# A change to a kernel

A Trainium2 kernel in Tile for eight cores. Each change is traced through the code before it is run; then its result is given, and at the end why.

## The inputs

From the reference program:

~~~python
D_MODEL = 1024
BATCH = 1
SEQ = 1024
DEPTH = 1
CHUNK = 64
RNN_WIDTH = 1024
RNN_HEADS = 8
RNN_HEAD_DIM = RNN_WIDTH // RNN_HEADS
CONV_WIDTH = 4
LRU_C = 8.0
SGU_WIDTH = 1024
SGU_GROUPS = 8
SGU_GROUP_DIM = SGU_WIDTH // SGU_GROUPS
SGU_BLOCK = 2 * CHUNK
D_FF = 3 * D_MODEL
FFN_CONV_WIDTH = 3
N_BRANCHES = 2
N_MOD = 6
EPS = 1e-6
IN_COLS = 2 * RNN_WIDTH + 2 * SGU_WIDTH + N_BRANCHES * D_MODEL
kernel_name = "hybrid_rglru_sgu_convffn_block"
_drawn_inputs = setup_float32
def setup_float32(seed: int = 0) -> dict:
    key = jax.random.key(0)
    ks = jax.random.split(key, 26)
    def nrm(k, shape, scale):
        return jax.random.normal(k, shape, jnp.float32) * scale
    a_c = jax.random.uniform(ks[12], (DEPTH, RNN_WIDTH), jnp.float32, 0.9, 0.999)
    s = a_c ** (1.0 / LRU_C)
    lru_lambda = jnp.log(s) - jnp.log1p(-s)
    return {
        "x": nrm(ks[0], (BATCH, SEQ, D_MODEL), 1.0),
        "c": nrm(ks[1], (BATCH, D_MODEL), 1.0),
        "w_ada": nrm(ks[2], (DEPTH, D_MODEL, N_MOD * D_MODEL), D_MODEL ** -0.5),
        "b_ada": nrm(ks[3], (DEPTH, N_MOD * D_MODEL), 0.02),
        "norm_mix_g": 1.0 + nrm(ks[4], (DEPTH, D_MODEL), 0.05),
        "w_in": nrm(ks[5], (DEPTH, D_MODEL, IN_COLS), D_MODEL ** -0.5),
        "rnn_conv_w": nrm(ks[6], (DEPTH, CONV_WIDTH, RNN_WIDTH), CONV_WIDTH ** -0.5),
        "rnn_conv_b": nrm(ks[7], (DEPTH, RNN_WIDTH), 0.02),
        "lru_w_a": nrm(ks[8], (DEPTH, RNN_HEADS, RNN_HEAD_DIM, RNN_HEAD_DIM), RNN_HEAD_DIM ** -0.5),
        "lru_b_a": nrm(ks[9], (DEPTH, RNN_WIDTH), 0.02),
        "lru_w_x": nrm(ks[10], (DEPTH, RNN_HEADS, RNN_HEAD_DIM, RNN_HEAD_DIM), RNN_HEAD_DIM ** -0.5),
        "lru_b_x": nrm(ks[11], (DEPTH, RNN_WIDTH), 0.02),
        "lru_lambda": lru_lambda,
        "sgu_ln_g": 1.0 + nrm(ks[13], (DEPTH, SGU_WIDTH), 0.05),
        "sgu_ln_b": nrm(ks[14], (DEPTH, SGU_WIDTH), 0.02),
        "sgu_w_s": nrm(ks[15], (DEPTH, SGU_GROUPS, SGU_BLOCK, SGU_BLOCK), SGU_BLOCK ** -0.5),
        "sgu_b_s": 1.0 + nrm(ks[16], (DEPTH, SGU_GROUPS, SGU_BLOCK), 0.1),
        "w_branch_a": nrm(ks[17], (DEPTH, RNN_WIDTH, D_MODEL), RNN_WIDTH ** -0.5),
        "w_branch_b": nrm(ks[18], (DEPTH, SGU_WIDTH, D_MODEL), SGU_WIDTH ** -0.5),
        "w_out": nrm(ks[19], (DEPTH, D_MODEL, D_MODEL), D_MODEL ** -0.5),
        "norm_ffn_g": 1.0 + nrm(ks[20], (DEPTH, D_MODEL), 0.05),
        "w_up": nrm(ks[21], (DEPTH, D_MODEL, 2 * D_FF), D_MODEL ** -0.5),
        "ffn_conv_w": nrm(ks[22], (DEPTH, FFN_CONV_WIDTH, 2 * D_FF), FFN_CONV_WIDTH ** -0.5),
        "ffn_conv_b": nrm(ks[23], (DEPTH, 2 * D_FF), 0.02),
        "w_down": nrm(ks[24], (DEPTH, D_FF, D_MODEL), D_FF ** -0.5),
        "norm_final_g": 1.0 + nrm(ks[25], (D_MODEL,), 0.05),
    }
def setup_float32(seed=0):
    import zlib
    import numpy as np
    out = dict(_drawn_inputs(seed))
    spreads = {}
    factors = {'lru_b_a': 38.301,
     'lru_b_x': 8.0,
     'sgu_ln_g': 6.996,
     'sgu_ln_b': 28.588,
     'ffn_conv_b': 6.072,
     'rnn_conv_b': 3.577,
     'sgu_b_s': 3.564,
     'norm_ffn_g': 2.725}
    for name, (base, spread) in spreads.items():
        noise = np.random.default_rng([zlib.crc32(name.encode()), seed]).standard_normal(out[name].shape)
        drawn = base * np.exp(spread * noise) if base else spread * noise
        out[name] = __import__('jax').numpy.asarray(drawn.astype(out[name].dtype))
    for name, factor in factors.items():
        out[name] = (out[name] * factor).astype(out[name].dtype)
    return out
def setup_inputs():
    return {k: jnp.asarray(v).astype(jnp.bfloat16) for k, v in setup_float32(0).items()}
~~~

## The kernel

This version passes the check below. Parts that the changes do not touch are left out, as marked.

~~~python
from concourse import mybir, bass, masks
from concourse.libnrt import PhysicalAddress, get_dma_mask_from_physical, logical_to_physical_core_id
BF = mybir.dt.bfloat16
F32 = mybir.dt.float32
AF = mybir.ActivationFunctionType
OP = mybir.AluOpType
SH = ("core_a", "core_b", "hbm")
EPS = 1e-6
def input_shard_spec():
    return {
        "rnn_conv_w": (None, None, SH),
        "rnn_conv_b": (None, SH),
        "lru_w_a": (None, SH, None, None),
        "lru_b_a": (None, SH),
        "lru_w_x": (None, SH, None, None),
        "lru_b_x": (None, SH),
        "lru_lambda": (None, SH),
        "sgu_ln_g": (None, SH),
        "sgu_ln_b": (None, SH),
        "sgu_w_s": (None, SH, None, None),
        "sgu_b_s": (None, SH, None),
    }
def kernel(tc, ins, outs):
    nc = tc.nc
    V, S, G, T = nc.vector, nc.scalar, nc.gpsimd, nc.tensor
    out = outs[0]
    def bc(ap, shape):
        return ap.to_broadcast(shape)
    def dep(later, earlier, reason):
        tc.add_manual_dep(
            later.ins, earlier.ins.name,
            mybir.DependencyInfo(mybir.DependencyClass.Sync, mybir.DependencyReason.DATA), reason=reason)
    with tc.sbuf_pool(name="sb", bufs=1) as pool, tc.psum_pool(name="ps", bufs=1) as pp, \
            tc.manual_schedule():
        def tl(shape, dt=BF, name=None, tag=None, bufs=None):
            kw = {}
            if tag is not None:
                kw["tag"] = tag
            if bufs is not None:
                kw["bufs"] = bufs
            return pool.tile(shape, dt, name=name, **kw)
        cnt = [0]
        def ps(tag="mm", shape=(128, 512), bufs=None, dt=F32):
            bufs = {"mm": 5, "bb": 2, "sm": 1}[tag]
            cnt[0] += 1
            return pp.tile(list(shape), dt, name=f"p{cnt[0]}_{tag}", tag=tag, bufs=bufs)
        e0r = tl([128, 8, 2], F32, "e0r")
        e1r = tl([128, 8, 4], F32, "e1r")
        str_ = [tl([128, 8, 24], F32, f"str{w}") for w in range(2)]
        yar = [tl([128, 8, 64], BF, f"yar{w}") for w in range(2)]
        ubr = [tl([128, 8, 64], BF, f"ubr{w}") for w in range(2)]
        tgr = [tl([128, 8, 2, 64], BF, f"tgr{w}") for w in range(2)]
        H2 = [tl([128, 8, 8, 64], BF, f"H2{w}") for w in range(2)]
        acr = [[tl([128, 8, 64], BF, f"acr{w}{j}") for j in range(3)] for w in range(2)]
        shared = [e0r, e1r, *str_, *yar, *ubr, *tgr, *H2, *acr[0], *acr[1]]
        with tc.collective(replica_groups=[list(range(8))], shared_outs=[s[:] for s in shared], sems=27) as cc:
            si = [0]
            groups = {}
            def xch(dst, src, a2a, grp=None, n=1):
                st = groups.setdefault(grp, [None, 0, []]) if grp else [None, 0, []]
                if st[0] is None:
                    st[0] = cc.sems[si[0]]
                    si[0] += 1
                if a2a:
                    pat = dict(rearrange="R p S f -> S p R f")
                else:
                    pat = dict(repeat="R p f -> S p R f")
                st[1] += cc.remote_dma_broadcast_einops(dst, src, remote_sem=st[0], **pat)
                st[2].append(dst)
                if len(st[2]) == n:
                    cc.wait_inc(st[0], st[1], acquire=st[2])
                return cc.last_trigger
            inflight = []
            def load(dst, src, nbytes, lim=1100000):
                d_ = nc.sync.dma_start(out=dst, in_=src)
                tot = nbytes
                for e, nb in reversed(inflight):
                    tot += nb
                    if tot > lim:
                        dep(d_, e, "bounded load depth")
                        break
                inflight.append((d_, nbytes))
                return d_
            X = ins["x"][0]
            wada = ins["w_ada"][0].rearrange("(k p) c -> p k c", p=128)
# ... lines 86 to 102 left out
            S.dma_start(out=rowsL[8:9, :], in_=ins["lru_lambda"][:, :])
            pid = nc.sync.partition_id()
            for w in range(2):
                load(xo[w * 64:(w + 1) * 64, :], xo_src[w, bass.ds(pid * 64, 64), :], 131072)
            ada1 = tl([128, 8, 256], BF, "ada1", tag="ada", bufs=2)
            for hh in range(2):
                load(ada1[:, 4 * hh:4 * hh + 4, :], wada[:, 4 * hh:4 * hh + 4, bass.ds(pid * 256, 256)], 262144,
                     lim=2000000)
            nc.sync.dma_start(out=rowsE[0:8, :], in_=ins["norm_mix_g"][0].rearrange("(a p) -> a p", p=128))
            nc.sync.dma_start(out=rowsE[8:10, :], in_=bada[bass.ds(pid * 2, 2), :])
            w_sec = {}
            winT = tl([128, 6144], BF, "winT", tag="win")
            def load_sec(nm, base, width):
                o = {"xr": 0, "zv": 1024, "gr": 2048, "zu": 3072, "g": 4096}[nm]
                w_sec[nm] = winT[:, o:o + 8 * width].rearrange("p (k c) -> p k c", k=8)
                return [load(w_sec[nm][:, 4 * h:4 * h + 4, :], win[:, 4 * h:4 * h + 4, bass.ds(pid * width + base, width)],
                             256000) for h in range(2)]
            load_sec("xr", 0, 128)
            first_w = load_sec("zv", 3072, 128)[0]
            nc.sync.dma_start(out=lwa[:], in_=ins["lru_w_a"][0, 0])
            nc.sync.dma_start(out=lwx[:], in_=ins["lru_w_x"][0, 0])
            nc.sync.dma_start(out=ws[:], in_=ins["sgu_w_s"][0, 0])
            gr_w = load_sec("gr", 1024, 128)[1]
            load_sec("g", 4096, 256)
            second_w = load_sec("zu", 2048, 128)[0]
            nc.sync.dma_start(out=rowsC[0:8, :], in_=ins["norm_ffn_g"][0].rearrange("(a p) -> a p", p=128))
            nc.sync.dma_start(out=rowsC[8:16, :], in_=ins["norm_final_g"][:].rearrange("(a p) -> a p", p=128))
            nc.sync.dma_start(out=rowsC[16:20, :], in_=bada[bass.ds(pid * 4 + 16, 4), :])
            nc.sync.dma_start(out=fcr[0:3], in_=fcw[:, :, bass.ds(pid * 384, 384)])
            nc.sync.dma_start(out=fcr[3:4], in_=fcb[:, :, bass.ds(pid * 384, 384)])
            def load_big(src, nm, tag):
                wt = tl([128, 8, 1024], BF, nm, tag=tag)
                s = src.rearrange("(k p) c -> p k c", p=128)
                for i in range(8):
                    load(wt[:, i, :], s[:, i, :], 262144)
                return wt
            wB = load_big(ins["w_branch_b"][0], "wB", "wb")
            wA = load_big(ins["w_branch_a"][0], "wA", "wa")
# ... lines 141 to 149 left out
            wu = tl([128, 8, 2, 384], BF, "wu")
            for kk in range(4):
                for s_ in range(2):
                    load(wu[:, 2 * kk:2 * kk + 2, s_, :], wup[:, 2 * kk:2 * kk + 2, s_, bass.ds(pid * 384, 384)],
                         200000)
            ones = tl([128, 512], BF, "ones")
            V.memset(ones[:], 1.0)
            identf = tl([128, 128], F32, "identf")
            masks.make_identity(nc, identf[:])
# ... lines 159 to 163 left out
            V.memset(mhalf[:], -0.5)
            epst = tl([128, 1], F32, "epst")
            V.memset(epst[:], EPS)
            dmy = tl([128, 2], F32, "dmy")
            V.memset(dmy[:], 0.5)
            for i, nm in enumerate(["rnn_conv_b", "lru_b_a", "lru_b_x"]):
                G.dma_start(out=rowsA[4 + i:5 + i, :], in_=ins[nm][:, :])
            G.dma_start(out=rowsA[0:4, :], in_=ins["rnn_conv_w"][0])
            def warm(n):
                p = ps("mm")
                for _ in range(n):
                    T.matmul(p[:], ones[:, 0:128], ones[:], start=True, stop=True)
            S.activation(dmy[:, 1:2], dmy[:, 0:1], AF.Gelu_apprx_tanh)
            warm(4)
            pL = ps("sm", bufs=2, dt=BF, shape=(128, 32))
            T.transpose(pL[:, 0:9], rowsL[:], ident[0:9, 0:9])
            colL = tl([128, 9], F32, "colL")
# ... lines 181 to 190 left out
            def own_rstd(w):
                b = slice(64 * w, 64 * w + 64)
                V.scalar_tensor_tensor(sqj[b, 0:512], xo[b, 0:512], 1.0 / 1024, xo[b, 0:512], OP.mult, OP.mult,
                                       accum_out=ssq[b, 0:1])
                S.activation(sqj[b, 512:1024], xo[b, 512:1024], AF.Square, scale=1.0 / 32, accum_out=ssq[b, 1:2])
                V.scalar_tensor_tensor(ssq[b, 0:1], ssq[b, 0:1], EPS, ssq[b, 1:2], OP.add, OP.add)
                G.tensor_tensor(ssq[b, 0:1], ssq[b, 0:1], mhalf[b, 0:1], OP.pow)
            def own_dg(w):
                b = slice(64 * w, 64 * w + 64)
                V.tensor_scalar(dg[b, :], ident[b, 64 * w:64 * w + 64], ssq[b, 0:1], None, OP.mult)
            own_rstd(0)
            own_dg(0)
            def ada_mm(wt, psum, n, col0):
                for q in range(n):
                    for k in range(8):
                        T.matmul(psum[:, col0 + q:col0 + q + 1], wt[:, k, q * 128:(q + 1) * 128], cact[:, k:k + 1],
                                 start=(k == 0), stop=(k == 7))
            e0s = tl([128, 2], F32, "e0s")
            xn = [tl([128, 8, 64], BF, f"xn{w}", tag="xn", bufs=2) for w in range(2)]
            def own_t(w):
                pn = [ps(t, shape=(128, 128 * n)) for t, n in (("bb", 1), ("mm", 1), ("mm", 2))]
                for k in range(8):
                    i = min(k // 2, 2)
                    T.matmul(pn[i][:, (k - 2 * i) * 64:(k - 2 * i + 1) * 64],
                             xo[64 * w:64 * w + 64, k * 128:(k + 1) * 128],
                             dg[64 * w:64 * w + 64, :], start=True, stop=True)
                return pn
            def own_ev(w, pn):
                r = [p_[:].rearrange("p (a b) -> p a b", b=64) for p_ in pn]
                S.activation(xn[w][:, 0:2, :], r[0], AF.Copy)
                if w == 1:
                    S.activation(xn[w][:, 2:4, :], r[1], AF.Copy)
                else:
                    V.tensor_copy(xn[w][:, 2:4, :], r[1])
                return S.activation(xn[w][:, 4:8, :], r[2], AF.Copy)
            def own_send(w, parts, after=None):
                for i_, (k0, k1) in enumerate(parts):
                    t_ = xch(H2[w][:, :, k0:k1, :].rearrange("p r k t -> p r (k t)"),
                             xn[w][:, k0:k1, :].rearrange("p k t -> p (k t)"), False,
                             *(("n1", 2) if w else ()))
                    if i_ == 0 and after is not None:
                        dep(t_, after, "loads first")
            own_ev(0, own_t(0))
            own_send(0, ((0, 2),))
            pm1 = ps("sm", bufs=2, shape=(128, 8))
            pA = ps("mm", dt=BF, shape=(128, 32))
# ... lines 237 to 243 left out
            pX = ps("bb", dt=BF, shape=(128, 1024), bufs=2)
# ... lines 245 to 260 left out
            hTs = {}
            def modulate(w, k, eng):
                h_ = tl([128, 512], BF, f"hT{w}{k}", tag=f"hT{k}", bufs=2)
                src = H2[w][:, :, k, :]
                dst = h_[:].rearrange("p (r t) -> p r t", t=64)
                if eng is S:
                    S.activation(dst, src, AF.Identity, bias=B1[:, k:k + 1], scale=A1[:, k:k + 1])
                else:
                    eng.tensor_scalar(dst, src, A1[:, k:k + 1], B1[:, k:k + 1], OP.mult, OP.add)
                hTs.setdefault(w, {})[k] = h_
            def sec_mm(w, nm, c0=0):
                p = ps("mm")
                for k in range(8):
                    T.matmul(p[:], w_sec[nm][:, k, c0:c0 + 128], hTs[w][k][:], start=(k == 0), stop=(k == 7))
                return p
# ... lines 276 to 278 left out
            def rnn_halo():
                V.tensor_scalar(hh[:], hx[:], cw[0], None, OP.mult)
                V.scalar_tensor_tensor(hh[:, 0:2], hx[:, 1:3], cw[1], hh[:, 0:2], OP.mult, OP.add)
                V.scalar_tensor_tensor(hh[:, 0:1], hx[:, 2:3], cw[2], hh[:, 0:1], OP.mult, OP.add)
            def rnn_mm(w):
                p = sec_mm(w, "xr")
                c1 = tl([128, 512], BF, f"c1{w}", tag="c1")
                S.activation(c1[:], p[:], AF.Identity, bias=cb, scale=cw[3])
                st8[w]["px"], st8[w]["c1"] = p, c1
            def rnn_cv(w):
                p, c1 = st8[w]["px"], st8[w]["c1"]
                xc = tl([128, 512], BF, f"xc{w}", tag="xc")
                if w == 1:
                    V.tensor_tensor(c1[:, 0:3], c1[:, 0:3], hh[:], OP.add)
                V.scalar_tensor_tensor(c1[:, 1:512], p[:, 0:511], cw[2], c1[:, 1:512], OP.mult, OP.add)
                V.scalar_tensor_tensor(c1[:, 2:512], p[:, 0:510], cw[1], c1[:, 2:512], OP.mult, OP.add)
                V.scalar_tensor_tensor(xc[:, 3:512], p[:, 0:509], cw[0], c1[:, 3:512], OP.mult, OP.add)
                V.tensor_copy(xc[:, 0:3], c1[:, 0:3])
                if w == 0:
                    V.tensor_copy(hx[:], p[:, 509:512])
                st8[w]["xc"] = xc
            def zv_mm(w):
                p = ps("mm")
                hT = hTs[w]
                for kh in range(2):
                    for t in range(4):
                        for k in range(4 * kh, 4 * kh + 4):
                            T.matmul(p[:, t * 128:(t + 1) * 128], hT[k][:, t * 128:(t + 1) * 128],
                                     w_sec["zv"][:, k, :], start=(t == 0 and k == 0), stop=(k == 7),
                                     skip_group_check=True)
                v = tl([128, 4, 128], BF, f"v{w}", tag="v", bufs=2)
                S.activation(v[:].rearrange("p a b -> p (a b)"), p[:], AF.Gelu_apprx_tanh)
                st8[w]["v"] = v
            def zv_stats(w):
                v = st8[w]["v"]
                st = tl([128, 24], F32, f"st{w}", tag="st", bufs=2)
                for t in range(4):
                    V.bn_stats(st[:, t * 6:(t + 1) * 6], v[:, t, :])
                xch(str_[w][:], st[:], False)
# ... lines 318 to 320 left out
                pr = ps("mm")
                T.matmul(pr[:], lwa[:], xc[:], start=True, stop=True)
                pi = ps("mm")
# ... lines 324 to 332 left out
            def rnn_exp(w):
                tr = st8[w]["tr"]
                S.activation(tr[:], tr[:], AF.Exp, bias=sp4[:], scale=sp4[:])
            def rnn_act(w):
                d = st8[w]
                tr, t_ = d["tr"], d["t_"]
                S.activation(t_[:], t_[:], AF.Sqrt, scale=0.25)
            def rnn_c1(w):
                d = st8[w]
                V.scalar_tensor_tensor(d["t_"][:], d["tr"][:], 1.0, d["t_"][:], OP.add, OP.mult)
                V.tensor_tensor(d["t_"][:], d["t_"][:], d["ti"][:], OP.mult)
            def rnn_c2(w):
                d = st8[w]
                h = tl([128, 512], F32, f"h{w}", tag="h")
                init = 0.0 if w == 0 else hcar[:]
                V.tensor_tensor_scan(h[:], d["tr"][:], d["t_"][:], init, OP.mult, OP.add)
                d["h"] = h
            def rnn_c3(w):
                d = st8[w]
                h = d["h"]
                yg = tl([128, 8, 64], BF, f"yg{w}", tag="yg", bufs=1)
                (G, V)[w].tensor_tensor(yg[:].rearrange("p a b -> p (a b)"), h[:], d["gr"][:], OP.mult)
                xch(yar[w][:], yg[:], True, f"b{w}", 3 - w)
                if w == 0:
                    V.tensor_copy(hcar[:], h[:, 511:512])
            def sec(w, nm, c0=0, key=None):
                st8[w]["p" + (key or nm)] = sec_mm(w, nm, c0)
            def gelu_of(w, nm):
                g = tl([128, 512], BF, f"{nm}_{w}", tag=f"gl{nm}", bufs=2)
                S.activation(g[:], st8[w]["p" + nm][:], AF.Gelu_apprx_tanh)
                st8[w][nm] = g
            def gate_mm(w, b):
                sec(w, "g", b * 128, f"g{b}")
            def gate_act(w, b):
                if b == 0:
                    st8[w]["tg"] = tl([128, 8, 2, 64], BF, f"tg{w}", tag="tg", bufs=1)
                tg = st8[w]["tg"]
                p = st8[w][f"pg{b}"]
                S.activation(tg[:, :, b, :], p[:].rearrange("p (s f) -> p s f", f=64), AF.Tanh, scale=0.5)
                if b == 1:
                    xch(tgr[w][:].rearrange("p s b f -> p s (b f)"), tg[:].rearrange("p s b f -> p s (b f)"), True,
                        f"b{w}", 3 - w)
            def sgu_norm1(w):
                mv = tl([128, 4, 2], F32, f"mv{w}", tag="mv")
                rs = tl([128, 4], F32, f"rs{w}", tag="rs")
                for t in range(4):
                    V.bn_aggr(mv[:, t, :], str_[w][:, :, t * 6:(t + 1) * 6])
                V.tensor_scalar(rs[:], mv[:, :, 1], EPS, None, OP.add)
                G.tensor_tensor(rs[:], rs[:], mhalf[:], OP.pow)
                st8[w]["mv"], st8[w]["rs"] = mv, rs
            def sgu_norm2(w):
                v, mv, rs = st8[w]["v"], st8[w]["mv"], st8[w]["rs"]
                for t in range(4):
                    G.tensor_scalar(v[:, t, :], v[:, t, :], mv[:, t, 0:1], rs[:, t:t + 1], OP.subtract, OP.mult)
            def mix_mm(w):
                v = st8[w]["v"]
                p = ps("mm")
                for t in range(4):
                    T.matmul(p[:, t * 128:(t + 1) * 128], v[:, t, :], wsT[:], start=True, stop=True)
                st8[w]["pmix"] = p
            def mix_ev(w):
                p = st8[w]["pmix"]
                sg = tl([128, 512], BF, f"sg{w}", tag="sg")
                V.scalar_tensor_tensor(sg[:].rearrange("p (a b) -> p a b", b=128),
                                       p[:].rearrange("p (a b) -> p a b", b=128), lng,
                                       bc(Cb[:, None, :], [128, 4, 128]), OP.mult, OP.add)
                ub = tl([128, 8, 64], BF, f"ub{w}", tag="ub", bufs=1)
                V.tensor_tensor(ub[:].rearrange("p a b -> p (a b)"), sg[:], st8[w]["zu"][:], OP.mult)
                xch(ubr[w][:], ub[:], True, *((f"b{w}", 3) if w == 0 else ()))
            for k, e_ in enumerate((V, V, V, G, V, V, V, V)):
                modulate(0, k, e_)
            own_dg(1)
            for i, nm in enumerate(["sgu_ln_g", "sgu_ln_b"]):
                G.dma_start(out=rowsB[i:1 + i, :], in_=ins[nm][:, :])
            G.dma_start(out=bsr[:], in_=ins["sgu_b_s"][0])
# ... lines 408 to 411 left out
            V.tensor_scalar(sp4[:], sp[:], -4.0, None, OP.mult)
            pP = ps("sm", dt=BF, shape=(128, 16))
            T.transpose(pP[:, 0:7], rowsA[:], ident[0:7, 0:7])
            colA = tl([128, 10], F32, "colA")
# ... lines 416 to 433 left out
            rnn_exp(0)
            pW = ps("sm", dt=BF, shape=(128, 136))
            T.transpose(pW[:, 0:128], ws[:], ident[:])
            T.transpose(pW[:, 128:130], rowsB[:], ident[0:2, 0:2])
# ... lines 438 to 440 left out
            gate_mm(0, 0)
            pC = ps("sm", bufs=2, shape=(128, 256))
            T.matmul(pC[:, 0:128], ones[:, 0:128], wsT[:], start=True, stop=True)
            T.matmul(pC[:, 128:256], ones[0:1, 0:128], bsr[:], start=True, stop=True)
            Cb = tl([128, 128], F32, "Cb")
            V.tensor_copy(Cb[:], pC[:, 128:256])
            V.scalar_tensor_tensor(Cb[:], pC[:, 0:128], lnb, Cb[:], OP.mult, OP.add)
            for k, e_ in enumerate((G, G, G, G, V, V, V, V)):
                modulate(1, k, e_)
            gate_act(0, 0)
# ... lines 451 to 453 left out
            sgu_norm2(0)
            rnn_act(0)
            rnn_c1(0)
            sec(0, "zu")
            pD = ps("sm", bufs=2, dt=BF, shape=(128, 64))
            T.transpose(pD[:, 0:20], rowsC[:], ident[0:20, 0:20])
            for i in range(6):
                T.transpose(pD[:, 20 + 4 * i:24 + 4 * i], fcr[:, i // 3, (i % 3) * 128:(i % 3 + 1) * 128],
                            ident[0:4, 0:4])
            colC = tl([128, 44], F32, "colC")
            V.tensor_copy(colC[:], pD[:, 0:44])
            gelu_of(0, "zu")
            rnn_mm(1)
            mix_mm(0)
            rnn_c2(0)
            rnn_c3(0)
            mix_ev(0)
            rnn_cv(1)
            zv_mm(1)
            zv_stats(1)
            sec(1, "gr")
            gelu_of(1, "gr")
            rnn_b(1)
            rnn_exp(1)
            rnn_act(1)
            sec(1, "zu")
            gelu_of(1, "zu")
            x2 = [tl([128, 8, 64], F32, f"x2{w}") for w in range(2)]
            r64 = lambda a: a.rearrange("p (a b) -> p a b", b=64)
            f3 = lambda a: a.rearrange("p a b c -> p (a b) c")
            def ws_half(p, wt, rhs, h, ms=range(4)):
                for m in ms:
                    for k in range(8):
                        T.matmul(p[:, m * 64:(m + 1) * 64], wt[:, k, (4 * h + m) * 128:(4 * h + m + 1) * 128],
                                 rhs[:, k, :], start=(k == 0), stop=(k == 7))
            mp = {}
            hs = (slice(0, 4), slice(4, 8))
            def branch_mm(w, b, halves=(0, 1), ms=range(4)):
                for h in halves:
                    if ms[0] == 0:
                        p = ps(("bb", "mm")[h], shape=(128, 256))
                        mp[(w, b, h)] = r64(p[:])
                        mp[(w, b, h, "p")] = p
                    ws_half(mp[(w, b, h, "p")], (wA, wB)[b], (yar, ubr)[b][w], h, ms)
            mpart = {}
            def m_mul(w, b, i, last=False):
                if i == 0:
                    mpart[(w, b)] = tl([128, 8, 64], F32, f"m{b}{w}", tag="F", bufs=3)
                    if last:
                        mp[w] = tl([128, 8, 64], BF, f"mm{w}", tag="m", bufs=2)
                tg = f3(tgr[w][:, 4 * b:4 * b + 4])
                V.scalar_tensor_tensor(mpart[(w, b)][:, hs[i], :], tg[:, hs[i], :], 1.0, mp[(w, b, i)], OP.add, OP.mult)
            def m_add(w, b, i):
                V.tensor_tensor(mp[w][:, hs[i], :], mpart[(w, b)][:, hs[i], :], mpart[(w, 1 - b)][:, hs[i], :], OP.add)
            def merge(w, b, last):
                for i in range(2):
                    m_mul(w, b, i, last)
                    if last:
                        m_add(w, b, i)
            def outproj(w):
                po = [ps(t, shape=(128, 256)) for t in ("bb", "mm")]
                for ph in ((0, 0), (0, 1), (1, 0), (1, 1)):
                    kh, mh = ph
                    for m in range(4):
                        for k in range(4 * kh, 4 * kh + 4):
                            T.matmul(po[mh][:, m * 64:(m + 1) * 64],
                                     wO[:, k, (4 * mh + m) * 128:(4 * mh + m + 1) * 128], mp[w][:, k, :],
                                     start=(m == 0 and k == 0), stop=(k == 7), skip_group_check=True)
                mp[(w, "o")] = po
            def addres(dst, po, gate, res, sq, nm):
                for i, h in enumerate(hs):
                    t1 = tl([128, 4, 64], F32, f"{nm}{i}", tag="H", bufs=2)
                    V.tensor_tensor(t1[:], r64(po[i][:]), bc(gate[:, h, None], [128, 4, 64]), OP.mult)
                    V.tensor_tensor(dst[:, h, :], t1[:], res[:, h, :], OP.add)
                    S.activation(sq[:, h, :], dst[:, h, :], AF.Square)
            def resid(w):
                sq = tl([128, 8, 64], BF, f"sq{w}", tag="sq", bufs=2)
                addres(x2[w], mp[(w, "o")], hg1, xoT[:, :, w, :], sq, f"bt{w}")
                mp[(w, "sq")] = sq
            def ymul(w):
                y = tl([128, 8, 64], F32, f"y{w}", tag="F", bufs=3)
                V.tensor_tensor(y[:], x2[w][:], bc(A2[:, :, None], [128, 8, 64]), OP.mult)
                mp[(w, "y")] = y
            def ssum(w):
                p = ps("sm", bufs=2, shape=(128, 64))
                for k in range(8):
                    T.matmul(p[:], ones[:, 0:128], mp[(w, "sq")][:, k, :], start=(k == 0), stop=(k == 7))
                rb = tl([128, 64], F32, f"rb{w}", tag="rb", bufs=2)
                S.activation(rb[:], p[:], AF.Sqrt, bias=epst[:], scale=1.0 / 1024)
                V.reciprocal(rb[:], rb[:])
                mp[(w, "rb")] = rb
                mp[(w, "h2")] = tl([128, 8, 64], BF, f"h2{w}", tag="h2", bufs=1)
            def h2_mul(w, h):
                y = mp[(w, "y")]
                V.tensor_tensor(y[:, h, :], y[:, h, :], bc(mp[(w, "rb")][:, None, :], [128, 4, 64]), OP.mult)
            def h2_add(w, h):
                h2 = mp[(w, "h2")]
                for k in range(h.start, h.stop):
                    op = S.activation(h2[:, k, :], mp[(w, "y")][:, k, :], AF.Identity, bias=B2[:, k:k + 1])
                xch(H2[w][:, :, h, :].rearrange("p r k t -> p r (k t)"),
                    h2[:, h, :].rearrange("p k t -> p (k t)"), False, *(("h1", 2) if w else ()))
                return op
            def h2_(w):
                for h in hs:
                    h2_mul(w, h)
                    h2_add(w, h)
# ... lines 560 to 564 left out
            B2 = tl([128, 8], F32, "B2")
            g2 = tl([128, 8], F32, "g2")
            r4 = lambda a: a.rearrange("p (a b) -> p a b", b=4)
            branch_mm(0, 0)
            merge(0, 1, False)
            merge(0, 0, True)
            pm2 = ps("sm", bufs=2, shape=(128, 8))
            for hh in range(2):
                ada_mm(ada2[hh], pm2, 2, 2 * hh)
            e1s = tl([128, 4], F32, "e1s")
            V.scalar_tensor_tensor(e1s[:], pm2[:, 0:4], 0.5, colC[:, 16:20], OP.mult, OP.add)
            xch(e1r[:], e1s[:], False)
            gate_mm(1, 0)
            gate_act(1, 0)
# ... lines 579 to 584 left out
            gate_act(1, 1)
            S.activation(dmy[:, 1:2], dmy[:, 0:1], AF.Sqrt)
            V.tensor_scalar(r4(hg1[:]), e1r[:, 0:2, :], 0.5, None, OP.mult)
            V.tensor_copy(r4(B2[:]), e1r[:, 2:4, :])
            V.scalar_tensor_tensor(r4(A2[:]), e1r[:, 4:6, :], 1.0, r4(colC[:, 0:8]), OP.add, OP.mult)
            V.tensor_copy(r4(g2[:]), e1r[:, 6:8, :])
            outproj(0)
            resid(0)
# ... lines 593 to 599 left out
            branch_mm(1, 0)
            h2_mul(0, hs[0])
            h2_add(0, hs[0])
            h2_mul(0, hs[1])
            h2_op = h2_add(0, hs[1])
            m_mul(1, 0, 0, True)
            m_add(1, 0, 0)
            m_mul(1, 0, 1)
            m_add(1, 0, 1)
            outproj(1)
            resid(1)
            wD = [None] * 3
            def load_down(j, tag):
                wt = tl([128, 8, 1024], BF, f"wD{j}", tag=tag)
                s = ins["w_down"][0].rearrange("(r j p) c -> j p r c", j=3, p=128)
                for i in range(8):
                    d_ = load(wt[:, i, :], s[j, :, i, :], 262144)
                    if i == j == 0:
                        dep(d_, h2_op, "exchange first")
                wD[j] = wt
            load_down(0, "wa")
            load_down(1, "wb")
            load_down(2, "wo")
            halo = [None] * 6
            zbs, cvs = {}, {}
            cc4 = lambda i, t: colC[:, 20 + 4 * i + t:21 + 4 * i + t]
            def up_mm(w, j, s_):
                i = s_ * 3 + j
                n = 6 * w + 2 * j + s_
                p = ps("mm")
                for k in range(8):
                    T.matmul(p[:], wu[:, k, s_, j * 128:(j + 1) * 128], H2[w][:, :, k, :],
                             start=(k == 0), stop=(k == 7))
                a = tl([128, 512], BF, f"fa{w}{i}", tag=["c1", "xc", "ti", "fa"][n % 4])
                S.activation(a[:], p[:], AF.Identity, bias=cc4(i, 3), scale=cc4(i, 2))
                zbs[(w, i)] = (p, a)
            def up_cv(w, j, s_):
                i = s_ * 3 + j
                p, a = zbs[(w, i)]
                if w == 1:
                    V.scalar_tensor_tensor(a[:, 0:1], halo[i][:, 1:2], cc4(i, 1), a[:, 0:1], OP.mult, OP.add)
                    V.scalar_tensor_tensor(a[:, 0:2], halo[i][:], cc4(i, 0), a[:, 0:2], OP.mult, OP.add)
                V.scalar_tensor_tensor(a[:, 1:512], p[:, 0:511], cc4(i, 1), a[:, 1:512], OP.mult, OP.add)
                V.scalar_tensor_tensor(a[:, 2:512], p[:, 0:510], cc4(i, 0), a[:, 2:512], OP.mult, OP.add)
                if w == 0:
                    halo[i] = tl([128, 2], F32, f"halo{i}")
                    V.tensor_copy(halo[i][:], p[:, 510:512])
                cvs[(w, i)] = a
            def up_gelu(w, j):
                g = tl([128, 512], BF, f"fg{w}{j}", tag=["sg", "fg"][(3 * w + j) % 2])
                S.activation(g[:], cvs[(w, j)][:], AF.Gelu_apprx_tanh)
                cvs[(w, j, "g")] = g
            def up_mul(w, j):
                ac = tl([128, 8, 64], BF, f"ac{w}{j}", tag="ac", bufs=3)
                V.tensor_tensor(ac[:].rearrange("p a b -> p (a b)"), cvs[(w, j, "g")][:], cvs[(w, 3 + j)][:], OP.mult)
                xch(acr[w][j][:], ac[:], True)
            def phaseC(w, j):
                up_mm(w, j, 0)
                up_cv(w, j, 0)
                up_mm(w, j, 1)
                up_gelu(w, j)
                up_cv(w, j, 1)
                up_mul(w, j)
            def down(p, w, j):
                nm = 8 // len(p)
                for m in range(8):
                    for k in range(8):
                        T.matmul(p[m // nm][:, (m % nm) * 64:(m % nm + 1) * 64],
                                 wD[j][:, k, m * 128:(m + 1) * 128], acr[w][j][:, k, :],
                                 start=(j == 0 and m % nm == 0 and k == 0), stop=(j == 2 and k == 7),
                                 skip_group_check=True)
            late = []
            xz = [tl([128, 8, 64, 2], BF, f"xz{w}") for w in range(2)]
            f2 = lambda a: a.rearrange("p a b -> p (a b)")
            def final_a(w, p):
                sq = tl([128, 8, 64, 2], BF, f"fsq{w}", tag="fsq", bufs=1)
                n, nm = len(p), 8 // len(p)
                for i in range(n):
                    h = slice(nm * i, nm * i + nm)
                    hf = (nm * i) // 4
                    x3 = xz[w][:, h, :, hf]
                    if w == 1 and i == n - 1:
                        for m in range(nm):
                            V.scalar_tensor_tensor(xz[w][:, nm * i + m, :, hf], p[i][:, m * 64:(m + 1) * 64],
                                                   g2[:, nm * i + m:nm * i + m + 1], x2[w][:, nm * i + m, :],
                                                   OP.mult, OP.add)
                        S.activation(sq[:, h, :, 0], x3, AF.Square)
                        V.tensor_tensor(sq[:, h, :, 1], x3, x3, OP.mult)
                    else:
                        t1 = tl([128, nm, 64], F32, f"ft{w}{i}", tag="H", bufs=2)
                        V.tensor_tensor(t1[:], r64(p[i][:]), bc(g2[:, h, None], [128, nm, 64]), OP.mult)
                        V.tensor_tensor(x3, t1[:], x2[w][:, h, :], OP.add)
                        for d in range(2):
                            S.activation(sq[:, h, :, d], x3, AF.Square)
                return sq
            def final_b(w, sq):
                pt = [ps("mm", shape=(128, 256)) for _ in range(2)]
                p2 = ps("sm", bufs=2, shape=(128, 8))
                for ks in (range(6), range(6, 8)):
                    for k in ks:
                        hf, kk = k // 4, k % 4
                        T.matmul(pt[kk // 2][:, (kk % 2) * 128:(kk % 2 + 1) * 128], f2(xz[w][:, k]),
                                 dgF[:, k, :], start=(kk % 2 == 0 and hf == 0), stop=(hf == 1),
                                 skip_group_check=True)
                    for k in ks:
                        T.matmul(p2[:, 0:1], f2(sq[:, k]), ones[:, 0:1], start=(k == 0), stop=(k == 7))
                rv = tl([128, 1], F32, f"frv{w}", tag="frv", bufs=2)
                S.activation(rv[:], p2[:, 0:1], AF.Sqrt, bias=epst[:], scale=1.0 / 1024)
                V.reciprocal(rv[:], rv[:])
                o = tl([128, 512], BF, f"o{w}", tag="o", bufs=1)
                S.activation(o[:, 0:256], pt[0][:], AF.Copy, scale=rv[:])
                V.tensor_scalar(o[:, 256:512], pt[1][:], rv[:], None, OP.mult)
                fr = H2[w][:].rearrange("p r k t -> p r (k t)")
                grps = (((1, 8),),) if w == 0 else (((4, 5),), ((5, 6), (1, 2)), ((2, 3),), ((6, 7), (3, 4)), ((7, 8),))
                sems = cc.sems[si[0]:si[0] + len(grps)]
                si[0] += len(grps)
                for arm in tc.SwitchCoreId([mybir.EngineType.Pool], n=256):
                    rank = arm.logical % 8
                    phys = [logical_to_physical_core_id(arm.logical - rank + r, arm.node_id_4, trn_type="TRN2")
                            for r in range(8)]
                    mask = [get_dma_mask_from_physical(p_, phys[0]) for p_ in phys]
                    pa = PhysicalAddress.from_phys(phys[0])
                    for sem, grp in zip(sems, grps):
                        if rank == 0:
                            cc.wait_inc(sem, sum(bin(mask[r]).count("1") for r0, r1 in grp for r in range(r0, r1)),
                                        acquire=[fr[:, r0:r1, :] for r0, r1 in grp])
                        elif any(r0 <= rank < r1 for r0, r1 in grp):
                            cc.remote_dma(fr[:, rank, :], o[:], remote_sem=sem, pid=pa.pnc,
                                          routing_id=pa.rid, dma_engine_mask=mask[rank])
                for n_, (r0, r1) in enumerate(((0, 1), *(g_ for grp in grps for g_ in grp))):
                    dst = out[0, w * 512 + r0 * 64:w * 512 + r1 * 64, :].rearrange("(r i) (h c) -> (i h) r c", i=64, h=2)
                    src = o[:, None, :] if r0 == 0 else fr[:, r0:r1, :]
                    eng = (nc.sync, nc.scalar)[w * (n_ % 2)]
                    if w == 1 and r0:
                        late.append((eng, dst, src))
                    else:
                        eng.dma_start(out=dst, in_=src)
            up_mm(0, 0, 0)
            ssum(1)
            S.activation(dmy[:, 1:2], dmy[:, 0:1], AF.Gelu_apprx_tanh)
            ymul(1)
            up_cv(0, 0, 0)
            up_mm(0, 0, 1)
            h2_(1)
            up_gelu(0, 0)
            up_cv(0, 0, 1)
            up_mul(0, 0)
            dgF = tl([128, 8, 128], BF, "dgF")
            for w in range(2):
                G.memset(xz[w][:], 0.0)
            for k in range(8):
                G.tensor_scalar(dgF[:, k, :], ident[:], colC[:, 8 + k:9 + k], None, OP.mult)
            phaseC(0, 1)
            phaseC(0, 2)
            phaseC(1, 0)
            phaseC(1, 1)
            pd0 = [ps(t, shape=(128, 256)) for t in ("bb", "mm")]
            down(pd0, 0, 0)
            phaseC(1, 2)
            down(pd0, 0, 1)
            down(pd0, 0, 2)
            f0 = final_a(0, pd0)
            pd1 = [ps(t, shape=(128, 128)) for t in ("bb", "mm", "mm", "bb")]
            down(pd1, 1, 0)
            final_b(0, f0)
            down(pd1, 1, 1)
            down(pd1, 1, 2)
            f1 = final_a(1, pd1)
            final_b(1, f1)
        for eng, dst, src in late:
            eng.dma_start(out=dst, in_=src)
~~~

## The check

Each version is built for the chip and then run in the instruction-level simulator with its race detector on. The run must end, and the outputs must be finite and agree with the reference within bounds. A version can fail by a data race, a semaphore race, a deadlock, NaN or inf, wrong values, a read of memory that it has not written, or a refusal by the build. The simulator fills memory that was never written with NaN and refuses most reads of bytes that still belong to an earlier tile. Tile gives a tile its slot at its first write; tiles of one tag take their slots in the order in which the code first writes them, while other ready work may be reordered; a deadlock over slots is found when the kernel is built.

## Change 1, to the kernel above

~~~diff
--- before.py
+++ after.py
@@ -50,10 +50,13 @@
         yar = [tl([128, 8, 64], BF, f"yar{w}") for w in range(2)]
         ubr = [tl([128, 8, 64], BF, f"ubr{w}") for w in range(2)]
         tgr = [tl([128, 8, 2, 64], BF, f"tgr{w}") for w in range(2)]
-        H2 = [tl([128, 8, 8, 64], BF, f"H2{w}") for w in range(2)]
-        acr = [[tl([128, 8, 64], BF, f"acr{w}{j}") for j in range(3)] for w in range(2)]
-        shared = [e0r, e1r, *str_, *yar, *ubr, *tgr, *H2, *acr[0], *acr[1]]
-        with tc.collective(replica_groups=[list(range(8))], shared_outs=[s[:] for s in shared], sems=27) as cc:
+        Ht = tl([128, 2, 8, 8, 64], BF, "Ht")
+        H2 = [Ht[:, w] for w in range(2)]
+        acX = [tl([128, 8, 128], BF, f"acX{j}") for j in range(3)]
+        frA = Ht[0:80].rearrange("p w r k t -> p (w r k t)").rearrange("p (r c) -> p r c", c=1024)
+        frB = tl([96, 8, 512], BF, "frB")
+        shared = [e0r, e1r, *str_, *yar, *ubr, *tgr, Ht, *acX, frB]
+        with tc.collective(replica_groups=[list(range(8))], shared_outs=[s[:] for s in shared], sems=29) as cc:
             si = [0]
             groups = {}
             def xch(dst, src, a2a, grp=None, n=1):
@@ -478,7 +481,8 @@
             rnn_act(1)
             sec(1, "zu")
             gelu_of(1, "zu")
-            x2 = [tl([128, 8, 64], F32, f"x2{w}") for w in range(2)]
+            x2t = tl([128, 8, 128], F32, "x2t")
+            x2 = [x2t[:, :, 64 * w:64 * w + 64] for w in range(2)]
             r64 = lambda a: a.rearrange("p (a b) -> p a b", b=64)
             f3 = lambda a: a.rearrange("p a b c -> p (a b) c")
             def ws_half(p, wt, rhs, h, ms=range(4)):
@@ -652,7 +656,7 @@
             def up_mul(w, j):
                 ac = tl([128, 8, 64], BF, f"ac{w}{j}", tag="ac", bufs=3)
                 V.tensor_tensor(ac[:].rearrange("p a b -> p (a b)"), cvs[(w, j, "g")][:], cvs[(w, 3 + j)][:], OP.mult)
-                xch(acr[w][j][:], ac[:], True)
+                xch(acX[j][:, :, 64 * w:64 * w + 64], ac[:], True)
             def phaseC(w, j):
                 up_mm(w, j, 0)
                 up_cv(w, j, 0)
@@ -660,57 +664,24 @@
                 up_gelu(w, j)
                 up_cv(w, j, 1)
                 up_mul(w, j)
-            def down(p, w, j):
-                nm = 8 // len(p)
+            def down(p, t0, t1, j):
+                nm, n = 8 // len(p), t1 - t0
                 for m in range(8):
                     for k in range(8):
-                        T.matmul(p[m // nm][:, (m % nm) * 64:(m % nm + 1) * 64],
-                                 wD[j][:, k, m * 128:(m + 1) * 128], acr[w][j][:, k, :],
+                        T.matmul(p[m // nm][:, (m % nm) * n:(m % nm + 1) * n],
+                                 wD[j][:, k, m * 128:(m + 1) * 128], acX[j][:, k, t0:t1],
                                  start=(j == 0 and m % nm == 0 and k == 0), stop=(j == 2 and k == 7),
                                  skip_group_check=True)
             late = []
-            xz = [tl([128, 8, 64, 2], BF, f"xz{w}") for w in range(2)]
             f2 = lambda a: a.rearrange("p a b -> p (a b)")
-            def final_a(w, p):
-                sq = tl([128, 8, 64, 2], BF, f"fsq{w}", tag="fsq", bufs=1)
-                n, nm = len(p), 8 // len(p)
-                for i in range(n):
-                    h = slice(nm * i, nm * i + nm)
-                    hf = (nm * i) // 4
-                    x3 = xz[w][:, h, :, hf]
-                    if w == 1 and i == n - 1:
-                        for m in range(nm):
-                            V.scalar_tensor_tensor(xz[w][:, nm * i + m, :, hf], p[i][:, m * 64:(m + 1) * 64],
-                                                   g2[:, nm * i + m:nm * i + m + 1], x2[w][:, nm * i + m, :],
-                                                   OP.mult, OP.add)
-                        S.activation(sq[:, h, :, 0], x3, AF.Square)
-                        V.tensor_tensor(sq[:, h, :, 1], x3, x3, OP.mult)
-                    else:
-                        t1 = tl([128, nm, 64], F32, f"ft{w}{i}", tag="H", bufs=2)
-                        V.tensor_tensor(t1[:], r64(p[i][:]), bc(g2[:, h, None], [128, nm, 64]), OP.mult)
-                        V.tensor_tensor(x3, t1[:], x2[w][:, h, :], OP.add)
-                        for d in range(2):
-                            S.activation(sq[:, h, :, d], x3, AF.Square)
-                return sq
-            def final_b(w, sq):
-                pt = [ps("mm", shape=(128, 256)) for _ in range(2)]
-                p2 = ps("sm", bufs=2, shape=(128, 8))
-                for ks in (range(6), range(6, 8)):
-                    for k in ks:
-                        hf, kk = k // 4, k % 4
-                        T.matmul(pt[kk // 2][:, (kk % 2) * 128:(kk % 2 + 1) * 128], f2(xz[w][:, k]),
-                                 dgF[:, k, :], start=(kk % 2 == 0 and hf == 0), stop=(hf == 1),
-                                 skip_group_check=True)
-                    for k in ks:
-                        T.matmul(p2[:, 0:1], f2(sq[:, k]), ones[:, 0:1], start=(k == 0), stop=(k == 7))
-                rv = tl([128, 1], F32, f"frv{w}", tag="frv", bufs=2)
-                S.activation(rv[:], p2[:, 0:1], AF.Sqrt, bias=epst[:], scale=1.0 / 1024)
+            xa = tl([128, 8, 80], BF, "xa")
+            xb = tl([128, 8, 48, 2], BF, "xb")
+            def final_rstd(p2, n, nm):
+                rv = tl([n, 1], F32, nm)
+                S.activation(rv[:], p2[0:n, 0:1], AF.Sqrt, bias=epst[0:n, :], scale=1.0 / 1024)
                 V.reciprocal(rv[:], rv[:])
-                o = tl([128, 512], BF, f"o{w}", tag="o", bufs=1)
-                S.activation(o[:, 0:256], pt[0][:], AF.Copy, scale=rv[:])
-                V.tensor_scalar(o[:, 256:512], pt[1][:], rv[:], None, OP.mult)
-                fr = H2[w][:].rearrange("p r k t -> p r (k t)")
-                grps = (((1, 8),),) if w == 0 else (((4, 5),), ((5, 6), (1, 2)), ((2, 3),), ((6, 7), (3, 4)), ((7, 8),))
+                return rv
+            def send0(fr, o, grps):
                 sems = cc.sems[si[0]:si[0] + len(grps)]
                 si[0] += len(grps)
                 for arm in tc.SwitchCoreId([mybir.EngineType.Pool], n=256):
@@ -726,11 +697,76 @@
                         elif any(r0 <= rank < r1 for r0, r1 in grp):
                             cc.remote_dma(fr[:, rank, :], o[:], remote_sem=sem, pid=pa.pnc,
                                           routing_id=pa.rid, dma_engine_mask=mask[rank])
+            def finalA_a(p):
+                sq = tl([128, 8, 80], BF, "fsqA")
+                for i, h in enumerate(hs):
+                    t1 = tl([128, 4, 80], F32, f"ftA{i}", tag="HA", bufs=2)
+                    V.tensor_tensor(t1[:], p[i][:].rearrange("p (a b) -> p a b", b=80),
+                                    bc(g2[:, h, None], [128, 4, 80]), OP.mult)
+                    V.tensor_tensor(xa[:, h, :], t1[:], x2t[:, h, 0:80], OP.add)
+                    S.activation(sq[:, h, :], xa[:, h, :], AF.Square)
+                return sq
+            def finalA_b(sq):
+                pt = [ps("mm", shape=(128, 512)) for _ in range(2)]
+                p2 = ps("sm", bufs=2, shape=(128, 8))
+                for k in range(8):
+                    T.matmul(pt[k // 4][0:80, (k % 4) * 128:(k % 4 + 1) * 128], xa[:, k, :], dgF[:, k, :],
+                             start=True, stop=True)
+                for k in range(8):
+                    T.matmul(p2[0:80, 0:1], sq[:, k, :], ones[:, 0:1], start=(k == 0), stop=(k == 7))
+                rv = final_rstd(p2, 80, "frvA")
+                o = tl([80, 1024], BF, "oA")
+                S.activation(o[:, 0:512], pt[0][0:80, :], AF.Copy, scale=rv[:])
+                V.tensor_scalar(o[:, 512:1024], pt[1][0:80, :], rv[:], None, OP.mult)
+                send0(frA, o, (((1, 4),), ((4, 6),), ((6, 8),)))
+                for r0, r1 in ((0, 1), (1, 4), (4, 6), (6, 8)):
+                    src = o[:, None, :] if r0 == 0 else frA[:, r0:r1, :]
+                    for b, i0, i1 in ((0, 0, 64), (512, 64, 80)):
+                        dst = out[0, b + r0 * 64:b + r1 * 64, :].rearrange("(r i) c -> i r c", i=64)
+                        nc.sync.dma_start(out=dst[0:i1 - i0], in_=src[i0:i1])
+            def finalB_a(p):
+                sq = tl([128, 8, 48, 2], BF, "fsqB")
+                for i in range(4):
+                    h, hf = slice(2 * i, 2 * i + 2), i // 2
+                    x3 = xb[:, h, :, hf]
+                    if i == 3:
+                        for m in range(2):
+                            V.scalar_tensor_tensor(xb[:, 2 * i + m, :, hf], p[i][:, m * 48:(m + 1) * 48],
+                                                   g2[:, 2 * i + m:2 * i + m + 1], x2t[:, 2 * i + m, 80:128],
+                                                   OP.mult, OP.add)
+                        S.activation(sq[:, h, :, 0], x3, AF.Square)
+                        V.tensor_tensor(sq[:, h, :, 1], x3, x3, OP.mult)
+                    else:
+                        t1 = tl([128, 2, 48], F32, f"ftB{i}", tag="HB", bufs=2)
+                        V.tensor_tensor(t1[:], p[i][:].rearrange("p (a b) -> p a b", b=48),
+                                        bc(g2[:, h, None], [128, 2, 48]), OP.mult)
+                        V.tensor_tensor(x3, t1[:], x2t[:, h, 80:128], OP.add)
+                        for d in range(2):
+                            S.activation(sq[:, h, :, d], x3, AF.Square)
+                return sq
+            def finalB_b(sq):
+                pt = [ps("mm", shape=(128, 256)) for _ in range(2)]
+                p2 = ps("sm", bufs=2, shape=(128, 8))
+                for ks in (range(6), range(6, 8)):
+                    for k in ks:
+                        hf, kk = k // 4, k % 4
+                        T.matmul(pt[kk // 2][0:96, (kk % 2) * 128:(kk % 2 + 1) * 128], f2(xb[:, k]),
+                                 dgF[:, k, :], start=(kk % 2 == 0 and hf == 0), stop=(hf == 1),
+                                 skip_group_check=True)
+                    for k in ks:
+                        T.matmul(p2[0:96, 0:1], f2(sq[:, k]), ones[:, 0:1], start=(k == 0), stop=(k == 7))
+                rv = final_rstd(p2, 96, "frvB")
+                o = tl([96, 512], BF, "oB")
+                S.activation(o[:, 0:256], pt[0][0:96, :], AF.Copy, scale=rv[:])
+                V.tensor_scalar(o[:, 256:512], pt[1][0:96, :], rv[:], None, OP.mult)
+                grps = (((4, 5),), ((5, 6), (1, 2)), ((2, 3),), ((6, 7), (3, 4)), ((7, 8),))
+                send0(frB, o, grps)
                 for n_, (r0, r1) in enumerate(((0, 1), *(g_ for grp in grps for g_ in grp))):
-                    dst = out[0, w * 512 + r0 * 64:w * 512 + r1 * 64, :].rearrange("(r i) (h c) -> (i h) r c", i=64, h=2)
-                    src = o[:, None, :] if r0 == 0 else fr[:, r0:r1, :]
-                    eng = (nc.sync, nc.scalar)[w * (n_ % 2)]
-                    if w == 1 and r0:
+                    dst = out[0, 512 + r0 * 64 + 16:512 + r0 * 64 + 64, :].rearrange(
+                        "(r i) (h c) -> (i h) r c", i=48, h=2)
+                    src = o[:, None, :] if r0 == 0 else frB[:, r0:r1, :]
+                    eng = (nc.sync, nc.scalar)[n_ % 2]
+                    if r0:
                         late.append((eng, dst, src))
                     else:
                         eng.dma_start(out=dst, in_=src)
@@ -745,26 +781,25 @@
             up_cv(0, 0, 1)
             up_mul(0, 0)
             dgF = tl([128, 8, 128], BF, "dgF")
-            for w in range(2):
-                G.memset(xz[w][:], 0.0)
+            G.memset(xb[:], 0.0)
+            G.memset(frB[:], 0.0)
             for k in range(8):
                 G.tensor_scalar(dgF[:, k, :], ident[:], colC[:, 8 + k:9 + k], None, OP.mult)
             phaseC(0, 1)
             phaseC(0, 2)
             phaseC(1, 0)
             phaseC(1, 1)
-            pd0 = [ps(t, shape=(128, 256)) for t in ("bb", "mm")]
-            down(pd0, 0, 0)
             phaseC(1, 2)
-            down(pd0, 0, 1)
-            down(pd0, 0, 2)
-            f0 = final_a(0, pd0)
-            pd1 = [ps(t, shape=(128, 128)) for t in ("bb", "mm", "mm", "bb")]
-            down(pd1, 1, 0)
-            final_b(0, f0)
-            down(pd1, 1, 1)
-            down(pd1, 1, 2)
-            f1 = final_a(1, pd1)
-            final_b(1, f1)
+            pdA = [ps(t, shape=(128, 320)) for t in ("bb", "mm")]
+            for j in range(3):
+                down(pdA, 0, 80, j)
+            fA = finalA_a(pdA)
+            pdB = [ps(t, shape=(128, 96)) for t in ("bb", "mm", "mm", "bb")]
+            down(pdB, 80, 128, 0)
+            finalA_b(fA)
+            down(pdB, 80, 128, 1)
+            down(pdB, 80, 128, 2)
+            fB = finalB_a(pdB)
+            finalB_b(fB)
         for eng, dst, src in late:
             eng.dma_start(out=dst, in_=src)
~~~

### Trace

1. Hunks in order.
 - Shared tiles: `H2[w]` become views of one tile `Ht` [128,2,8,8,64]. Six `acr` become three `acX[j]` [128,8,128]. `frA` views partitions 0:80 of `Ht`. `frB` [96,8,512] is new. `sems` goes from 27 to 29.
 - `x2[w]` become halves of `x2t`.
 - `up_mul` sends into `acX[j][:, :, 64w:64w+64]`.
 - `down` takes a token range. `xz`, `final_a` and `final_b` go; `xa`, `xb`, `final_rstd` and `send0` come.
 - finalA (80 tokens) and finalB (48 tokens) are new, with tags `HA`, `HB` and new output DMAs.
 - Tail: Pool memsets of `xb` and `frB`; all of `down` moves behind `phaseC(1, 2)`.

2. Views. `Ht[:, w]` is [128,8,8,64], so `H2[w][:, :, k, :]` keeps its shape in `modulate` and `up_mm`. The flat row holds 2·8·8·64 = 8192 elements, which is 8 × 1024, so `frA` row r covers elements 1024r to 1024r+1023. Rows 0–3 lie in window 0 and rows 4–7 in window 1. Only dim 0 carries partitions. Legal.

3. Semaphores. The old final used 1 + 5; the new uses 3 (`((1, 4),), ((4, 6),), ((6, 8),)`) plus 5. The difference is 2, and 27 + 2 = 29. Each `send0` slices from `si[0]` and advances it, so no semaphore is shared. The wait counts mask bits of the same ranks that send: for (5,6),(1,2) it is mask[5] and mask[1]. The counts agree.

4. `acX`. For j=0, w=0 the exchange lands in columns 0:64 of each row, and w=1 in 64:128. Disjoint bytes, each with its own semaphore and an acquire on its slice. `down(pdA, 0, 80, j)` reads both halves, and all six exchanges are issued earlier. The strided destination resembles that of `own_send`, whose rows are also separated. Nobody reads `acX` unwritten.

5. Can a peer overwrite core 0's `Ht` while core 0 still reads it in `up_mm`? A sender runs `cc.remote_dma(fr[:, rank, :], o[:], ...)` with `oA`, which needs `xa`, hence `down` with j=2 over columns 64:80. That needs core 0's w=1, j=2 exchange. Core 0 sends it from `ac`, computed from both gelu and conv results of `up_mm(1, 2, 0)` and `up_mm(1, 2, 1)`. The latter is the last PE reader of `Ht`, and the Trainium skill's TensorE page says matmuls complete in program order. So rows 4–7, in window 1, are free too, as are rows 1–3. Had part A used only window 0 tokens this would break; columns 64:80 close it.

6. Core 0's reads: `acquire=[fr[:, r0:r1, :] ...]` precedes the sync DMAs on `frA[:, r0:r1, :]`, and the acquired rows equal those read. Other ranks read their own `Ht`, filled by the h2 exchange: finite.

7. `frB` on ranks other than 0 has no arrival, yet the late DMAs read it. `G.memset(frB[:], 0.0)` fills all 96 partitions, so no unwritten byte is read. That adds a question on core 0: is the memset ordered before the peers' remote writes? A peer's `oB` needs core 0's six `ac` exchanges. Those of j=1, j=2 and all of w=1 come after the memset in the code, five exchanges later at the end. The printed lines do not show which engine issues them; `SwitchCoreId([mybir.EngineType.Pool])` encloses the comparable sends, so Pool is likely. The memset would then precede eight `dgF` operations and those sends on one queue. The GPSIMD page warns that consecutive Pool instructions are no barrier between cores, and the PSUM page that a sequencer instruction follows dispatch, not completion. No explicit wait on the memset is visible on core 0 before its `ac` sends. In time, the memset is followed by four whole `phaseC` calls (0,1 to 1,1) and (1,2). This remains a possible formal gap, depending on how the sends are built; it is not a certain fault.

8. PSUM in part A. `pdA` tiles hold 4·80 = 320 fp32 = 1280 bytes, inside a bank. For p[0], m=0, k=0, j=0 starts and clears the bank; m=1 finds clear bits and overwrites; j=1 adds. `pt` of 512 fp32 fills a bank exactly. There each of the four matmuls has start and stop set: data of earlier columns survive since only bits are cleared, and nothing accumulates. M=80 writes partitions 0:80, and only those are read. p2 accumulates alone in an `sm` bank.

9. PSUM in part B. `pdB` holds 2·48 = 96 columns. `f2(xb[:, k])` is [128,96], row 2i+h. k=0 starts pt[0], k=1 finds bits clear, k=2 starts pt[1], k=3 overwrites, and k=4..7 add with hf=1. In `xb` the other slot is zero from the memset, so row 2i takes k 0–3 and row 2i+1 takes k 4–7. `sq` fills both slots, so both rows get the full sum of squares. Right values.

10. Slots. `bb` has 2: pdA[0], pdB[0], then pdB[3] waits for pdA[0], which V releases in `finalA_a`, issued before `down(pdB, 80, 128, 0)`. `mm` has 5: pdA[1], pdB[1], pdB[2], pt, pt. Earlier `up_mm` tiles are drained by `up_cv(1, 2, ...)` ahead. finalB's pair reuses pdA[1] and a later one, all with readers already issued. `sm`'s p2 of A is read before B's. No cycle.

11. Output rows. Token t of rank r, window w is row 512w + 64r + t. A, r0=4, r1=6: b=0 gives rows 256:384, `src[0:64]`; b=512 gives rows 768:896, `dst[0:16]` from `src[64:80]`. B: rows 512+64·r0+16 to +64, 48 rows; every B range has r1 = r0+1, so i=48 divides exactly once. (i h) has step 512 in DRAM. All 1024 rows are written once.

12. Other operands. `x2t[:, h, 0:80]` needs window 1, written by `resid(1)` long before. `epst[0:n, :]` and rv [n,1] match. The scalar operands are [80,1] and [96,1] at partition 0, with PSUM inputs single per V instruction.

13. Space: +8192 (`frB`), −4096+2816 (`xz`), −2048+2816 (`fsq`), −1024+3072 (`o`), +2560+768 (`HA`, `HB`) gives 13056 bytes per partition. The total cannot be formed since tiles are left out.

14. Pool at the tail. Core 0's waits for A come after its last `ac` send, so peers are not starved; peers' sends of A and B need only exchanges already issued. No cross-core cycle appears.

15. Weighing. Shapes, counts, rows and slots close. The riskiest new remote write, `frA` over `Ht`, is closed by `acX[j][:, k, t0:t1]` needing core 0's window 1. The `frB` memset against remote arrivals leaves a possible race, ordered if core 0's later Pool sends follow it. The forecast is a pass, with the race as the main alternative.

Verdict before the run: it passes the check (chance of passing: 68 in 100).

### Result

The version failed with a data race.

~~~text
concourse.bass_interp.WorkerRaceCondition: Worker process crashed during simulation: 1 (exit code 1)
Worker 1 raised bass_rust.RaceCondition: Multi-core race on frB_116: prior op issued by core 0, current op issued by core 2 (detected on core 0)
WRITE(frB_116) without proper synchronization with prior op WRITE(frB_116) which is core 0 Pool instruction #36, but this WRITE is only synchronized with core 0 Pool instructions through #34.
Prior Instruction I-1325 :  PL Memset out=[dt.bfloat16@frB_116_set:[[4096, 96], [1, 4096]]] mode=Const constant=0  layer=timed_kernel
Current Instruction I-2323 :  PL RemoteDMAHostgenTriggerAnt wait:S[monotonic_255]>=R[Pool_monotonic_255_cnt] out=[dt.bfloat16@frB_116_set+1024:[[4096, 96], [1, 512]]] in=[dt.bfloat16@oB_2309_set:[[512, 96], [1, 512]]] local_sem_update=SyncUpdate(sync_type='semaphore', id=130, ant_name='DMAHOSTGEN0_88', update_mode='sem-add-imm', update_value=16, update_reg=None) dma_engine_masks=[65535] alu_ops=[0] n_srcs=[1] n_dsts=[1] dst_core_ids=[4] dst_routing_ids=[0] dst_write_sems=[127] dst_write_sem_names=['collective_26_88'] src_core_ids=[256] src_read_sems=[256] src_read_sem_names=['']  layer=timed_k [cut]
Prior Instruction Traceback:
File "kernel.py", line 785, in kernel
G.memset(frB[:], 0.0)
Current Instruction Traceback:
File "kernel.py", line 803, in kernel
finalB_b(fB)
File "kernel.py", line 763, in finalB_b
send0(frB, o, grps)
File "kernel.py", line 698, in send0
cc.remote_dma(fr[:, rank, :], o[:], remote_sem=sem, pid=pa.pnc,
~~~

## Trying a fix

Step 7 left this race open. Core 0's Pool #36 is `G.memset(frB[:], 0.0)`; core 2's `oB` write to row 2 is ordered only through #34. This repair uses a peer-awaited Pool result behind the memset: `yg0`, sent into `yar[0]`, printed and used by `branch_mm(0, 0)`.

~~~diff
--- before.py
+++ after.py
@@ -458,4 +458,5 @@
             rnn_act(0)
             rnn_c1(0)
+            G.memset(frB[:], 0.0)
             sec(0, "zu")
             pD = ps("sm", bufs=2, dt=BF, shape=(128, 64))
@@ -783,5 +784,4 @@
             dgF = tl([128, 8, 128], BF, "dgF")
             G.memset(xb[:], 0.0)
-            G.memset(frB[:], 0.0)
             for k in range(8):
                 G.tensor_scalar(dgF[:, k, :], ident[:], colC[:, 8 + k:9 + k], None, OP.mult)
~~~

The memset now precedes the Pool multiply of `rnn_c3(0)`. Its exchange waits for `yg0`, and every peer reads `yar[0]` before it can form `oB`, so the memset lies inside the known Pool prefix. `frB` is live from the start, so space and semaphore counts stay. The main risk is a later fault that the race hid, such as an accumulation or row error in the new final parts; the trace found none. Chance of passing: 87 in 100.

The patched version passed the check.

The run confirms that a memset ahead of the multiply behind `yg0` removes the race, and that none of the new final code fails the check; the patched version was not run on a chip. The patch cures the fault. It gives up the clear's place in the tail, beside the `phaseC` calls. Left there but issued by `V`, the clear would precede the last `ac` write on one engine, and core 0's last exchange waits for that write; this was not run.

## Why change 1 failed

A peer's send is ordered after the clear only if something that the peer waited for was itself issued after a wait on the clear, or on a later compute instruction of the engine that ran it, or after an explicit drain of that engine. Core 0's last exchanges wait for `ac`, written by `V.tensor_tensor`, which reads nothing that the memset writes. That their triggers sit on the Pool queue is an inference, and it would not help: a trigger's place there does not carry the memset's completion. The Trainium skill's GPSIMD page agrees that completion gates only what waits on the instruction's semaphore.

In the passing kernel, receives landed in `H2`, which is never cleared; only the local `xz` was.

On a chip the memset would be done long before, with eight `dgF` operations and five `phaseC` calls between, so only the checker objects; not run.

The trace in hindsight. Step 7 reached the right pair and left it undecided: "This remains a possible formal gap, depending on how the sends are built; it is not a certain fault." Step 15 then called it "ordered if core 0's later Pool sends follow it", which takes queue position for completion, against the warning cited in step 7 itself. The printed code after the memset decided it: follow a peer's `oB` back through `acX` to core 0's last exchange, then through `ac` and `cvs`; no operand touches `frB` and no `dep` names the memset. Elapsed time is no order to a race detector. The patched version puts the same memset where a Pool result that peers need comes after it.

Step 14 is also false where it treats core 0's waits for A as executing on Pool: `cc.wait_inc`, as called here, declares a count and by itself holds no engine. Its conclusion, no cross-core cycle, is unharmed. The counts in steps 2, 3, 11 and 13 recount correctly, and the passing run shows no second fault.

To carry over. When a change clears a buffer that peers write remotely, trace a chain of real waits from the clear's completion to something the peers need before sending. A send's later place on the Pool queue is no such wait; a later Pool result that the send waits for is one.
